# A change to a kernel

A Trainium2 kernel in raw Bass. Each change is traced through the code before it is run; then its result is given, and at the end why.

## The inputs

From the reference program:

~~~python
D_MODEL = 1024
BATCH = 1
SEQ = 256
DEPTH = 2
N_MIXERS = 2
CONV_WIDTH = 3
ATTN_GROUPS = ((128, 1), (512, 4), (2048, 16))
N_GROUPS = len(ATTN_GROUPS)
HEADS_PER_GROUP = 5
HEAD_DIM = 64
ATTN_WIDTH = N_GROUPS * HEADS_PER_GROUP * HEAD_DIM
ROPE_THETA = 10000.0
D_FF = 2816
N_EXPERTS = 8
TOP_K = 2
D_FF_EXPERT = 2816
RMS_EPS = 1e-6
N_EVEN = (DEPTH + 1) // 2
N_ODD = DEPTH // 2
GRID_W = 64
NA_HEADS = 4
SW_HEADS = 6
SW_KV_HEADS = 2
AX_HEADS = 6
AX_KV_HEADS = 2
MIX_WIDTH = (NA_HEADS + SW_HEADS + AX_HEADS) * HEAD_DIM
NA_WIN_ROWS = 8
NA_WIN_COLS = 16
SW_RADIUS = 128
BLOCK = 128
T5_BUCKETS = 32
T5_MAX_DIST = 128
FFN_HIDDEN = ((8 * D_MODEL + 3 * 256 - 1) // (3 * 256)) * 256
IN_SPLITS = (NA_HEADS * HEAD_DIM, NA_HEADS * HEAD_DIM, NA_HEADS * HEAD_DIM,
             SW_HEADS * HEAD_DIM, SW_KV_HEADS * HEAD_DIM, SW_KV_HEADS * HEAD_DIM,
             AX_HEADS * HEAD_DIM, AX_KV_HEADS * HEAD_DIM, AX_KV_HEADS * HEAD_DIM)
IN_WIDTH = sum(IN_SPLITS)
def setup_inputs(seed=0):
    out = dict(first_inputs(seed))
    for name, value in second_inputs(seed + 1).items():
        if name != "x":
            out[name + "_2"] = value
    return out
def setup_inputs(seed=0):
    import zlib
    import numpy as np
    out = dict(_drawn_inputs(seed))
    spreads = {}
    factors = {'g_attn_2': 8.0,
     'rpb_na_2': 5.952,
     'sink_sw_2': 8.0,
     't5_table_2': 7.857,
     'gq_ax_2': 8.0,
     'gk_ax_2': 8.0,
     'g_group_2': 8.0,
     'g_ffn_2': 8.0,
     'g_final_2': 5.45}
    for name, (base, spread) in spreads.items():
        noise = np.random.default_rng([zlib.crc32(name.encode()), seed]).standard_normal(out[name].shape)
        drawn = base * np.exp(spread * noise) if base else spread * noise
        out[name] = __import__('jax').numpy.asarray(drawn.astype(out[name].dtype))
    for name, factor in factors.items():
        out[name] = (out[name] * factor).astype(out[name].dtype)
    return out
~~~

## The kernel

This version passes the check below. Parts that the changes do not touch are left out, as marked.

~~~python
import math
from contextlib import ExitStack
import concourse.bass as bass
import numpy as np
from concourse import mybir
F32 = mybir.dt.float32
F32R = mybir.dt.float32r
I32 = mybir.dt.int32
U32 = mybir.dt.uint32
ALU = mybir.AluOpType
ACT = mybir.ActivationFunctionType
AXX = mybir.AxisListType.X
P = 128
S = 256
T = S // P
D = 1024
DC = D // P
F = 2816
FW = 256
STEPS = F // FW
# ... lines 21 to 25 left out
H1 = 15
HG = 5
W1 = H1 * HD
QKV1 = 3 * W1
QKV2 = 2048
H2 = 16
# ... lines 32 to 43 left out
MOD_W = 1024
MOD_SLOTS = 4
MOD_COLS, MOD_GATE = 2 * DC, DC
N_CONV_IN, N_CONV_OUT = 0, 24
N_FFN0 = 32
N_QKV1 = N_FFN0 + FFN_UNITS
N_WO1 = N_QKV1 + 24
N_MOE = N_WO1 + W1 // KR
assert N_MOE % R == 0 and N_MOE % H == 0 and FFN_UNITS % R == 0 and FFN_UNITS % H == 0
N_IN2, N_WO2, N_FFN2 = 0, 16, 24
LAYER_UNITS = N_FFN2 + FFN_UNITS
V_NORM, V_C, V_CONV, V_GA, V_GF, V_GG, V_ROWS = 0, 32, 48, 72, 88, 104, 120
C_ID, C_ONE, C_LT, C_IO, C_I8, C_FREQ, C_COS, C_SIN = 0, 128, 256, 384, 512, 520, 552, 616
C_W = 680
def ffn_order():
    order = []
    for j in range(STEPS + 2):
        if j < STEPS:
            order += [("gu", j, u) for u in range(4)]
        if j >= 2:
            order += [("down", j - 2, u) for u in range(FK)]
    return order
ORDER = ffn_order()
POS = {key: k for k, key in enumerate(ORDER)}
def mod_order():
    order = []
    for m in range(8):
        order += [(m, False, k, third) for k in range(DC) for third in range(2)]
        order += [(m, True, k, 2) for k in range(DC)]
    return order
MOD_ORDER = mod_order()
MOD_IN_CONV = MOD_GATE + MOD_COLS
# ... lines 76 to 81 stand in the diff
ROWS_NORMED = 20
HEAD_ORDER = (10, 1, 0, 11, 12, 3, 2, 13, 14, 5, 4, 15, 6, 7, 8, 9)
BIASED = [h for h in HEAD_ORDER if h < 10]
def spread(total, count, k):
    return (k + 1) * total // count - k * total // count if k < count else 0
def constants():
    c = np.zeros((P, C_W), np.float32)
    c[:, C_ID:C_ID + P] = np.eye(P)
    c[:, C_ONE:C_ONE + P] = 1.0
    c[:, C_LT:C_LT + P] = np.triu(np.ones((P, P)), 1)
    c[:, C_IO:C_IO + P] = np.arange(P)
    c[:, C_I8:C_I8 + E] = np.arange(E)
    c[:, C_FREQ:C_FREQ + 32] = np.float32(10000.0) ** (-np.arange(0, HD, 2, dtype=np.float32) / HD)
    freq = np.float32(10000.0) ** (-np.arange(0, 32, 2, dtype=np.float32) / 32)
    t = np.arange(S)
    ang = np.stack([(t // GW).astype(np.float32)[:, None] * freq, (t % GW).astype(np.float32)[:, None] * freq], 1)
    for at, f in ((C_COS, np.cos), (C_SIN, np.sin)):
        c[:, at:at + 64] = f(ang).astype(np.float32).reshape(T, P, 32).transpose(1, 0, 2).reshape(P, 64)
    q, k = np.arange(S)[:, None], np.arange(S)[None, :]
    masks = [(k <= q) & (q - k <= 128), (k <= q) & ((q - k) % 4 == 0), (k <= q) & ((q - k) % 16 == 0)]
    qc, kc = q % GW, k % GW
    start = np.clip(qc - 8, 0, GW - 16)
    masks.append((kc >= start) & (kc < start + 16))
    m = np.where(np.stack(masks), 0.0, NEG).astype(np.float32)
    m = np.ascontiguousarray(m.reshape(4, T, P, S).transpose(2, 0, 1, 3))
    rel = (S - 1) - np.arange(REL)
    n = np.abs(rel)
    nf = np.maximum(n, 8).astype(np.float32)
    large = 8 + (np.log(nf / np.float32(8)) / np.float32(math.log(16)) * 8).astype(np.int32)
    bucket = (rel > 0) * 16 + np.where(n < 8, n, np.minimum(large, 15))
    hot = np.zeros((33, REL), np.float32)
# ... lines 113 to 119 left out
def build(nc, g, out, ctx):
    def sb(name, shape, dt=F32):
        return ctx.enter_context(nc.sbuf_tensor(name, shape, dt))
    def sem(name):
        return ctx.enter_context(nc.semaphore(name))
# ... lines 125 to 130 left out
    silu_c = sb("silu_c", [P, 16])
# ... lines 132 to 136 left out
    mod_ab = sb("mod_ab", [P, 2, 2, DC])
    mod_acc = sb("mod_acc", [P, 3 * D])
    mod_in = sb("mod_in", [P, MOD_SLOTS, MOD_W])
# ... lines 140 to 145 left out
    xstat = sb("head_stats", [P, 3, T, H2])
    ale = sb("head_weights", [P, T, H2])
# ... lines 148 to 152 left out
    rwf = sb("router_in", [P, DC, E])
    rwh = sb("router_high", [P, DC, E], F32R)
    rwl = sb("router_low", [P, DC, E], F32R)
# ... lines 156 to 175 left out
    hf = ex("hT_whole", [P, DC, S])
# ... lines 177 to 179 left out
    rt = ex("router_tmp", [P, 16, T, E])
    ridx = ex("router_idx", [P, T, E], U32)
    experts.close()
    mixers_again = ExitStack()
    mixers_again.enter_context(nc.sbuf_tensor("mixer_region", [P, T * QKV1 + 16 * S + 3 * T * S + 2 * T * S + 8 * P], F32))
    ctx.enter_context(mixers_again)
    ps = ctx.enter_context(nc.psum_tensor("ps", [P, 8, 512], F32))
    ident = table[:, C_ID:C_ID + P]
    ones = table[:, C_ONE:C_ONE + P]
    scratch = nc.dram_tensor("t5_by_distance", (6, REL), F32).ap()
    rpb_rev = nc.dram_tensor("rpb_reversed", (2 * 4 * 15, 31), F32).ap()
    class Flow:
        def __init__(self, k):
            self.raw_in = [sem(f"raw_in{k}_{i}") for i in range(R)]
            self.hi = sem(f"unit_high{k}")
            self.lo = sem(f"unit_split{k}")
            self.used = sem(f"unit_used{k}")
            self.silu = sem(f"silu_done{k}")
            self.act = sem(f"act_done{k}")
            self.tr = sem(f"actT_in_psum{k}")
            self.ath = sem(f"actT_high{k}")
            self.atl = sem(f"actT_split{k}")
    fa, fb = Flow("A"), Flow("B")
    s_table, s_x, s_pos, s_hotb, s_t5 = sem("table_in"), sem("x_in"), sem("pos_in"), sem("buckets_in"), sem("t5_in")
    s_vec = [sem(f"vec_in{i}") for i in range(7)]
    s_small = [sem(f"small_in{i}") for i in range(4)]
    s_vz, s_vt, s_cols, s_sc = sem("vecs_zeroed"), sem("vecsT_in_psum"), sem("cols_ready"), sem("silu_c_ready")
    s_bz = sem("t5_in_psum")
    s_rpi, s_rpr, s_bs, s_bw = sem("rpb_in"), sem("rpb_turned"), sem("t5_in_sbuf"), sem("t5_in_dram")
    s_az, s_bias = sem("mod_cols_zeroed"), sem("mod_cols_bias_in")
    s_gz, s_gbias = sem("mod_gate_zeroed"), sem("mod_gate_bias_in")
    s_min = [sem(f"mod_in{i}") for i in range(MOD_SLOTS)]
    s_mused, s_mred, s_gred = sem("mod_unit_used"), sem("mod_cols_in_psum"), sem("mod_gate_in_psum")
    s_mga, s_mcol = sem("mod_gate_ready"), sem("mod_cols_ready")
    dch = sem("vector_chain")
    ach = sem("scalar_chain")
    s_xn, s_htp, s_hth, s_htl = sem("xn_ready"), sem("hT_in_psum"), sem("hT_high_done"), sem("hT_split")
    s_part, s_res = sem("proj_part_in_psum"), sem("residual_rows_added")
    s_sq, s_rstd, s_xna = sem("squares_summed"), sem("rstd_ready"), sem("xn_scalar_half")
    s_haf = sem("hT_whole_out")
    s_cva, s_cvd, s_cy, s_cyT = sem("conv_bc_out"), sem("conv_v_out"), sem("conv_w2_term"), sem("conv_done")
    s_qa, s_qd, s_q = sem("qkv_tile0_out"), sem("qkv_tile1_out"), sem("qkv_ready")
    s_qtp, s_qte = sem("qkT_in_psum"), sem("qkT_out")
    s_sc_ps, s_max, s_exp = sem("scores_in_psum"), sem("max_ready"), sem("exp_done")
    s_ptp, s_pte, s_pv = sem("probT_in_psum"), sem("probT_out"), sem("pv_in_psum")
    s_y, s_yTp, s_yTh, s_yTl = sem("y_ready"), sem("yT_in_psum"), sem("yT_high"), sem("yT_split")
    s_mask = sem("masks_in")
    s_bin = [sem("bias_in0"), sem("bias_in1")]
    s_al, s_ale = sem("lse_ready"), sem("lse_exp_done")
    s_rot = sem("rope_angles"), sem("rope_tables")
    s_fg, s_fgu = sem("final_gain_in"), sem("final_gain_used")
    s_now = sem("rank_gate_copied")
    s_rw, s_rwh, s_rws = sem("router_in_s"), sem("router_high_s"), sem("router_split_s")
    s_hb, s_hbe = sem("h_back_in_psum"), sem("h_tokens_ready")
    s_lg, s_le, s_lex, s_msk, s_rk, s_flag = (sem(n) for n in (
        "logits_in_psum", "top2_gap", "top2_exp", "route_masks", "ranks_in_psum", "passes_ready"))
    s_hot, s_gat, s_xeh, s_xel = sem("gather_hot_ready"), sem("gathered"), sem("xe_high"), sem("xe_split")
    s_hTp, s_hTe = sem("hotT_in_psum"), sem("hotT_out")
    s_yh, s_yl, s_scat, s_macc = sem("y_high_done"), sem("y_split"), sem("scattered"), sem("moe_added")
    s_mz = sem("moe_zeroed")
    s_fin, s_store = sem("rows_finished"), sem("stored")
    kp = lambda w: w.rearrange("(k p) n -> p k n", p=P)
    def blocks_source(w, width):
        v = kp(w)
        return lambda n: (v[:, 2 * (n % 4):2 * (n % 4) + 2, (n // 4) * width:(n // 4 + 1) * width], 2, width)
    def rows_source(w, rows=P):
        v = w.rearrange("(k p) n -> p k n", p=rows)
        return lambda n: (v[:, n, :], 1, D)
# ... lines 248 to 321 left out
    def norm_gain(m):
        at = V_NORM + 8 * m if m < 4 else (V_GA, V_GF)[(m - 4) % 2] + 8 * ((m - 4) // 2)
        return cols[:, at:at + DC]
    def split_ahead(j):
        if j <= STEPS:
            at = POS["gu", j, 3] + 1 if j < STEPS else POS["down", STEPS - 2, 0]
            return min(at + LEAD, FFN_UNITS)
# ... lines 329 to 335 left out
    def _(sp):
        sp.dma_start(table[:, :], g["c_table"]).then_inc(s_table, 16)
        mod_at, gain_gone = [0], []
        def mods(n):
            for q in range(mod_at[0], mod_at[0] + n):
                m, _, k, third = MOD_ORDER[q]
                w = mod_source(m)[0]
                if q >= MOD_SLOTS:
                    sp.wait_ge(s_mused, q - MOD_SLOTS + 1)
                if q >= MOD_BEFORE_SECOND and q % MOD_SLOTS == 0 and not gain_gone:
                    sp.wait_ge(s_fgu, 1)
                    gain_gone.append(q)
                sp.dma_start(mod_in[:, q % MOD_SLOTS, :], w[k * P:(k + 1) * P, third * MOD_W:(third + 1) * MOD_W])\
                    .then_inc(s_min[q % MOD_SLOTS], 16)
            mod_at[0] += n
        def phase(f, n0, count, src, it=0, rows=P, between=0, moe_end=0):
            for k in range(count):
                issue_unit(sp, f, n0, k, it, src(k), rows, moe_end)
                mods(spread(between, min(count, MOD_OVER_FFN), k))
# ... lines 355 to 361 left out
        mods(MOD_COLS)
        phase(fa, N_CONV_IN, 24, blocks(g["conv_w_in"][0], 512), between=MOD_IN_CONV)
        phase(fa, N_CONV_OUT, 8, rows_of(g["conv_w_out"][0]))
        phase(fa, N_FFN0, FFN_UNITS, ffn_source(g["ffn_w_gate"][0], g["ffn_w_up"][0], g["ffn_w_down"][0]),
              between=MOD_GATE + MOD_COLS)
        phase(fa, N_QKV1, 24, blocks(g["attn_w_qkv"][0], 480), between=MOD_GATE + MOD_COLS)
        phase(fa, N_WO1, W1 // KR, rows_of(g["attn_w_o"][0], KR), rows=KR)
        mods(MOD_GATE + MOD_COLS)
# ... lines 370 to 380 left out
            with sp.Fori(E, 2 * E) as it:
                experts_pass(it, it - E)
        with sp.Else():
            sp.nop()
        sp.wait_ge(s_mused, MOD_BEFORE_SECOND)
        sp.dma_start(mod_in[:, 0, :], g["final_g"].partition_broadcast(P)).then_inc(s_fg, 16)
        for l in range(2):
            n0 = l * LAYER_UNITS
            phase(fb, n0 + N_IN2, 16, lambda k: blocks(g["w_in_2"][l], 512)(4 * ORDER_IN2[k // 4] + k % 4),
                  between=MOD_GATE, moe_end=N_MOE + E * FFN_UNITS + E * FFN_UNITS * more)
            phase(fb, n0 + N_WO2, 8, rows_of(g["w_o_2"][l]))
            mods(MOD_COLS)
            phase(fb, n0 + N_FFN2, FFN_UNITS,
                  ffn_source(g["w_gu_2"][l][:, 0:F], g["w_gu_2"][l][:, F:2 * F], g["w_down_2"][l]),
                  between=MOD_GATE + (MOD_COLS if l == 0 else 0))
        sp.wait_ge(s_mused, len(MOD_ORDER))
        sp.dma_start(mod_in[:, 0, :], g["g_final_2"].partition_broadcast(P)).then_inc(s_fg, 16)
        for t in range(T):
            sp.wait_ge(s_fin, t + 1)
            sp.dma_start(out.rearrange("b (t p) d -> p (b t) d", p=P)[:, t, :], x[:, t, :]).then_inc(s_store, 16)
        sp.wait_ge(s_store, 16 * T)
    @block.gpsimd
    def _(pool):
        pool.memset(vecs, 0.0).then_inc(s_vz, 1)
        pool.wait_ge(s_vz, 1)
        rows = [(V_NORM, 32, g["norm_g"].rearrange("a b (k p) -> (a b k) p", p=P)),
                (V_C, 8, g["c"].rearrange("a (k p) -> (a k) p", p=P)),
                (V_C + 8, 8, g["c_2"].rearrange("a (k p) -> (a k) p", p=P)),
                (V_CONV, 24, g["conv_w"].rearrange("a i (k p) -> (a i k) p", p=P)),
                (V_GA, 16, g["g_attn_2"].rearrange("a (k p) -> (a k) p", p=P)),
                (V_GF, 16, g["g_ffn_2"].rearrange("a (k p) -> (a k) p", p=P)),
# ... lines 412 to 417 stand in the diff
                pool.wait_ge(s_mred, m)
# ... lines 419 to 424 stand in the diff
            pool.wait_ge(s_gz, m + 1)
            pool.dma_start(mod_acc[0:1, 2 * D:3 * D], bias[:, 2 * D:3 * D]).then_inc(s_gbias, 16)
            if m == 0:
                pool.dma_start(gains[:, :, 0, :], g["gq_ax_2"].partition_broadcast(P)).then_inc(s_small[0], 16)
                pool.dma_start(gains[:, :, 1, :], g["gk_ax_2"].partition_broadcast(P)).then_inc(s_small[1], 16)
                pool.dma_start(sinks[:, :, :], g["sink_sw_2"].partition_broadcast(P)).then_inc(s_small[2], 16)
    def mods_done(m, gate):
        return m * (MOD_COLS + MOD_GATE) + MOD_COLS + (MOD_GATE if gate else 0)
    HT = lambda s: 8 * s
    def head_list(second):
        heads = []
        if not second:
            for h in range(H1):
                heads.append((h // 2, h % 2, 8 + h // 2, h % 2, 2 * W1 + h * HD))
            return heads
        for h in range(4):
            heads.append((h // 2, h % 2, 2 + h // 2, h % 2, 512 + h * HD))
        for grp, (c0, v0) in enumerate(((4, 1280), (8, 1920))):
            for h in range(6):
                kv = h // 3
                same = kv == h % 2
                heads.append((c0 + h // 2, h % 2, c0 + 3 if same else 12 + grp, h % 2, v0 + kv * HD))
        return heads
    def key_tiles(second, qt):
        return T if second or qt else 1
    def head_order(second):
        return HEAD_ORDER if second else tuple(range(H1))
    HEADS_BEFORE = [0, H1, H1 + H2]
    YT0 = [0, 5, 9]
    TRANS = [16, 14, 14]
    TRANS_BEFORE = [0, 8, 15]
    @block.tensor
    def _(pe):
# ... lines 458 to 466 left out
        def sum_cols(m):
            pe.wait_ge(s_mused, mods_done(m, False))
            if m == 0:
                pe.wait_ge(s_cols, 1)
            for c in range(2 * DC):
                last = pe.matmul(ps[:, 7, c:c + 1], mod_acc[:, c * P:(c + 1) * P], ones[:, 0:1], start=True, stop=True)
            last.then_inc(s_mred, 1)
        def sum_gate(m):
            pe.wait_ge(s_mused, mods_done(m, True))
            for half in range(2):
                at = 2 * D + half * 512
                last = pe.matmul(ps[:, 4 + half, :], ones, mod_acc[:, at:at + 512], start=True, stop=True)
            last.then_inc(s_gred, 1)
        def normed_T(s):
            if s:
                pe.wait_ge(s_mga, s)
            for t, banks in ((0, (0, 1)), (1, (0, 1)), (0, (2,)), (1, (2,)), (0, (3,)), (1, (3,))):
                for b in banks:
# ... lines 485 to 490 left out
                    for c in (b, b + 4):
                        at = (c // 4) * S + t * P
                        last = pe.transpose(ps[:, 4 + b, at:at + P], xn[:, t, c * P:(c + 1) * P], ident)
                    if t == 1:
                        last.then_inc(s_htp, 1)
        def conv_in():
            for n in range(24):
# ... lines 498 to 505 left out
                for ci in range(4):
                    bank = 2 * (nb % 2) + ci // 2
                    dst = ps[:, bank, (ci % 2) * S:(ci % 2 + 1) * S]
                    for kk in range(2):
# ... lines 510 to 512 left out
                        last = product(pe, dst, wh, wl, hTh[:, k, :], hTl[:, k, :],
                                       start=(k == 0 and ci % 2 == 0), stop=k == DC - 1, skip_group_check=True)
# ... lines 515 to 539 left out
        def project_in(f, n0, nblocks, width, s, q0):
            for b in range(nblocks):
# ... lines 542 to 544 left out
                for kpair in range(4):
                    n = n0 + 4 * b + kpair
                    pe.wait_ge(f.lo, n + 1)
                    for t in range(T):
                        for kk in range(2):
# ... lines 550 to 552 left out
                            last = product(pe, ps[:, 2 * (b % 2) + t, 0:width],
# ... lines 554 to 556 left out
                                           start=k == 0, stop=k == DC - 1)
                    last.then_inc(f.used, 1)
        def qk_transposes(a):
# ... lines 560 to 564 left out
            for pair in range(TRANS[a] // 2):
# ... lines 566 to 568 left out
                for i in range(2):
                    c = 2 * pair + i
                    for t in range(T):
                        at = i * S + t * P
                        dst = ps[:, 4 + pair % 4, at:at + P]
# ... lines 574 to 587 left out
        def attention(a):
# ... lines 589 to 595 left out
            for p in range(pairs + 2):
# ... lines 597 to 607 left out
                for j in pair(p - 1):
# ... lines 609 to 611 left out
                    for qt in range(T):
                        for kt in range(key_tiles(second, qt)):
                            at = (qt * key_tiles(second, 0) + kt) * P
                            last = pe.transpose(ps[:, 6 + j % 2, at:at + P],
# ... lines 616 to 629 left out
        def y_transposes(a):
            w = KR if a == 0 else P
            chunks = W1 // KR if a == 0 else DC
            pe.wait_ge(s_y, a + 1)
            for pair in range(chunks // 2):
                if pair >= 4:
                    pe.wait_ge(s_yTl, 2 * YT0[a] + 2)
                for i in range(2):
                    c = 2 * pair + i
                    for t in range(T):
                        at = i * S + t * P
                        last = pe.transpose(ps[0:w, 4 + pair % 4, at:at + P], xn[:, t, c * w:(c + 1) * w], ident)
                last.then_inc(s_yTp, 1)
        def swiglu(f, n0, step0, tiles, it=0, first=(), hooks=None, gate=None):
            units, steps = FFN_UNITS * it, STEPS * it
            for j in range(STEPS + 2):
                if j < STEPS:
                    if j == 0:
                        for sm, v in first:
# ... lines 649 to 651 left out
                    for u in range(4):
                        n = n0 + POS["gu", j, u]
                        pe.wait_ge(f.lo, n + 1 + units)
                        for t in range(tiles):
                            for kk in range(2):
# ... lines 657 to 659 left out
                                last = product(pe, ps[:, gu_bank(j, tiles) + t, :],
# ... lines 661 to 663 left out
                                               start=k == 0, stop=k == DC - 1)
# ... lines 665 to 667 left out
                if 1 <= j <= STEPS:
# ... lines 669 to 672 left out
                    for t in range(tiles):
                        for kk in range(FK):
                            at = kk * S + t * P
                            last = pe.transpose(ps[:, 6, at:at + P], act[:, t, kk * P:(kk + 1) * P], ident)
# ... lines 677 to 679 left out
                if j == STEPS and gate is not None:
                    sum_gate(gate)
# ... lines 682 to 708 left out
            if gate in (1, 5):
                sum_cols(gate + 1)
# ... lines 711 to 716 left out
        project_out(fa, N_CONV_OUT, DC, P, lambda k: (s_cyT, 1))
        normed_T(1)
        first_ht = HT(1)
        swiglu(fa, N_FFN0, 0, T, gate=1)
# ... lines 721 to 731 left out
        for t in range(T):
            for c in range(DC):
# ... lines 734 to 737 left out
        for t in range(T):
            for c in range(DC):
                last = product(pe, ps[:, 7, t * E:(t + 1) * E], hTh[:, c, t * P:(t + 1) * P],
                               hTl[:, c, t * P:(t + 1) * P], rwh[:, c, :], rwl[:, c, :],
                               start=c == 0, stop=c == DC - 1)
# ... lines 743 to 752 left out
        def gather(value):
            pe.wait_ge(s_hot, value)
            for c in range(DC):
# ... lines 756 to 773 left out
        def expert(it):
# ... lines 775 to 782 left out
            swiglu(fa, N_MOE, STEPS, 1, it, first=[(s_xel, it + 1), (fa.act, STEPS + STEPS * it)],
# ... lines 784 to 798 left out
        for l in range(2):
# ... lines 800 to 813 left out
            project_out(fb, n0 + N_WO2, DC, P, lambda k: (s_yTl, 2 * YT0[1 + l] + k + 1))
            normed_T(s + 1)
            first_ht = HT(s + 1)
            swiglu(fb, n0 + N_FFN2, l * STEPS, T, gate=s + 1)
    @block.scalar
    def _(ac):
# ... lines 820 to 830 left out
        ac.activation(silu_c[:, :], cols[:, V_C:V_C + 16], ACT.Silu).then_inc(s_sc, 1)
# ... lines 832 to 843 left out
        def hT_high(s):
            ac.wait_ge(s_mcol, s + 1)
            for c in range(DC):
# ... lines 847 to 887 left out
        def attention(a, f, n_out, rows=P):
# ... lines 889 to 891 left out
            for p in range((n + 1) // 2):
                pair = range(2 * p, min(2 * p + 2, n))
                for i in pair:
# ... lines 895 to 901 left out
                    if second and h < 10 and BIASED.index(h) + 2 < 10:
                        bias_load(a, BIASED.index(h) + 2)
# ... lines 904 to 934 left out
        def yT_high(a):
            w = KR if a == 0 else P
            chunks = W1 // KR if a == 0 else DC
# ... lines 938 to 969 left out
        ac.activation(hTh[:, 0:DC, :].rearrange("p a b -> p (a b)"), cT, ACT.Copy).then_inc(s_cy, 1)
# ... lines 971 to 1002 left out
        ac.activation(ale[:, :, 0:H1], ale[:, :, 0:H1], ACT.Exp, scale=0.125).then_inc(s_ale, 1)
# ... lines 1004 to 1015 left out
        def xe_high(v):
            ac.wait_ge(s_gat, v)
            ac.activation(hTh[:, 0:DC, 0:P], ps[:, 2:4, :].rearrange("p a (c s) -> p (a c) s", c=4), ACT.Copy)\
# ... lines 1019 to 1088 left out
    def _(ve):
# ... lines 1090 to 1094 left out
        def rsqrt(v, y, b, done=None):
            link(ve.tensor_scalar(b.bitcast(I32), v.bitcast(I32), 1, None, ALU.arith_shift_right))
            link(ve.tensor_scalar(y.bitcast(I32), b.bitcast(I32), -1.0, float(0x5F3759DF), ALU.mult, ALU.add))
            for i in range(3):
                link(ve.scalar_tensor_tensor(out=b, in0=y, scalar=-0.5, in1=v, op0=ALU.mult, op1=ALU.mult))
                link(ve.tensor_tensor(b, b, y, ALU.mult))
                last = ve.scalar_tensor_tensor(out=y, in0=b, scalar=1.5, in1=y, op0=ALU.add, op1=ALU.mult)
                if i < 2 or done is None:
                    link(last)
                else:
                    last.then_inc(done[0], 1)
                    ve.wait_ge(*done)
        ve.memset(qkT[32:33, 0, 0:6], 1.0)
        ve.wait_ge(s_vt, 1)
        ve.tensor_copy(cols[:, :], ps[:, 7, 0:V_ROWS]).then_inc(s_cols, 1)
        ve.wait_ge(s_rpi, 16)
        ve.tensor_copy(qkv[0:120, 640:671], qkv[0:120, 600:631][:, ::-1]).then_inc(s_rpr, 1)
        ve.wait_ge(s_pos, 16)
        ve.wait_ge(s_table, 16)
        link(ve.tensor_copy(small[:, 98:100], small[:, 96:98].bitcast(I32)))
        sin_a, cos_a = rope_ang[:, 1, :, :], rope_ang[:, 0, :, :]
        for t in range(T):
            link(ve.tensor_scalar(cos_a[:, t, :], table[:, C_FREQ:C_FREQ + 32], small[:, 98 + t:99 + t], None, ALU.mult))
        link(ve.tensor_scalar(rope_k[:, :, :], cos_a, 1.0 / (2 * math.pi), 12582912.0, ALU.mult, ALU.add))
        link(ve.tensor_scalar(rope_k[:, :, :], rope_k[:, :, :], -12582912.0, None, ALU.add))
        c1 = 6.28125
        c2 = float(np.float32(2 * math.pi - c1).view(np.int32) & ~0xFFF)
        c2 = float(np.int32(c2).view(np.float32))
        c3 = 2 * math.pi - c1 - c2
        link(ve.scalar_tensor_tensor(out=sin_a, in0=rope_k[:, :, :], scalar=-c1, in1=cos_a, op0=ALU.mult, op1=ALU.add))
        link(ve.scalar_tensor_tensor(out=sin_a, in0=rope_k[:, :, :], scalar=-c2, in1=sin_a, op0=ALU.mult, op1=ALU.add))
        link(ve.scalar_tensor_tensor(out=sin_a, in0=rope_k[:, :, :], scalar=-c3, in1=sin_a, op0=ALU.mult, op1=ALU.add))
        link(ve.tensor_scalar(cos_a, sin_a, math.pi / 2, None, ALU.add))
        link(ve.tensor_scalar(rope_k[:, :, :], cos_a, math.pi, -2 * math.pi, ALU.is_gt, ALU.mult))
        link(ve.tensor_tensor(cos_a, cos_a, rope_k[:, :, :], ALU.add))
        ve.tensor_scalar(rope_ang[:, :, :, :], rope_ang[:, :, :, :], 3.1415925, -3.1415925, ALU.min, ALU.max)\
# ... lines 1131 to 1138 stand in the diff
                    ve.wait_ge(s_gbias, 16 * (m + 1))
                ve.wait_ge(s_min[q % MOD_SLOTS], 16 * (q // MOD_SLOTS + 1))
                if k >= 1:
                    ve.wait_ge(s_mused, q if gate else q - 1)
                acc = mod_acc[:, third * MOD_W:(third + 1) * MOD_W]
                at = k if m < 4 else DC + k
                ve.scalar_tensor_tensor(out=acc, in0=mod_in[:, q % MOD_SLOTS, :], scalar=silu_c[:, at:at + 1],
                                        in1=acc, op0=ALU.mult, op1=ALU.add).then_inc(s_mused, 1)
            mod_at[0] += n
        def mod_cols(m):
            ve.wait_ge(s_mred, m + 1)
            ve.scalar_tensor_tensor(out=mod_ab[:, m % 2, 0, :], in0=ps[:, 7, DC:2 * DC], scalar=1.0,
                                    in1=norm_gain(m), op0=ALU.add, op1=ALU.mult)
            ve.tensor_copy(mod_ab[:, m % 2, 1, :], ps[:, 7, 0:DC]).then_inc(s_mcol, 1)
        def residual(s, f=None, end=None):
            ve.wait_ge(s_mga, s + 1)
            before = ROWS_DONE[s] - PARTS
            for part in range(PARTS):
                t, half = part // 2, part % 2
                cut = slice(half * 512, (half + 1) * 512)
                src = macc[:, t, cut]
                if f is not None:
                    if part < PARTS - 1:
                        ve.wait_ge(s_part, (PARTS - 1) * PSUM_RESIDUALS.index(s) + part + 1)
                    else:
                        ve.wait_ge(f.used, end)
                    src = ps[:, part, :]
                link(ve.tensor_tensor(xn[:, t, cut], src, gate_bc[:, cut], ALU.mult))
                ve.tensor_tensor(x[:, t, cut], x[:, t, cut], xn[:, t, cut], ALU.add).then_inc(s_res, 1)
            ve.wait_ge(s_res, before + PARTS)
        def summed_rstd(before, done=None):
            ve.wait_ge(s_sq, before + PARTS)
            link(ve.scalar_tensor_tensor(out=small[:, 0:2], in0=small[:, 100:102], scalar=EPS, in1=small[:, 102:104],
                                         op0=ALU.add, op1=ALU.add))
            rsqrt(small[:, 0:2], small[:, 2:4], small[:, 4:6], done)
        def token_rstd(done):
            for t in range(T):
                ve.tensor_tensor_reduce(out=xn[:, t, :], in0=x[:, t, :], in1=x[:, t, :], scale=1.0, scalar=0.0,
                                        op0=ALU.mult, op1=ALU.add, accum_out=small[:, t:t + 1]).then_inc(dch, 1)
            chain[0] += T
            ve.wait_ge(dch, chain[0])
            link(ve.tensor_scalar(small[:, 0:2], small[:, 0:2], 1.0 / D, EPS, ALU.mult, ALU.add))
            rsqrt(small[:, 0:2], small[:, 2:4], small[:, 4:6], done)
        def norm(s, before=None):
# ... lines 1183 to 1188 left out
        def hT_low(s, whole=None, after=None):
            for c in range(DC):
# ... lines 1191 to 1194 left out
                ve.tensor_scalar(dst, ps[:, 4 + c % 4, (c // 4) * S:(c // 4 + 1) * S],
                                 mod_ab[:, s % 2, 0, c:c + 1], mod_ab[:, s % 2, 1, c:c + 1],
                                 ALU.mult, ALU.add).then_inc(s_haf, 1)
# ... lines 1198 to 1201 left out
            ve.wait_ge(s_htl, 8 * s + DC)
# ... lines 1203 to 1207 left out
        def swiglu(f, n0, step0, tiles, it=0, skip=0, hooks=None, between=0, opening=None):
            k = 0
            for j in range(STEPS + 2):
                while k < split_ahead(j):
# ... lines 1212 to 1215 left out
                    mods(spread(between, MOD_OVER_FFN, k))
# ... lines 1217 to 1232 left out
        def rotate(view_a, view_b, cs, sn, shape):
# ... lines 1234 to 1243 left out
            ve.tensor_tensor(view_b, tmp[2], tmp[3], ALU.add).then_inc(dch, 1)
            chain[0] += 2
            ve.wait_ge(dch, chain[0])
        def rope_first(part):
            for t in range(T):
                v = qkv[:, t * QKV1 + part * W1:t * QKV1 + (part + 1) * W1].rearrange("p (h a b) -> p h a b", h=H1, a=2)
                cs = rope_cs[:, 0, t, :][:, None, :].broadcast_to((P, H1, 32))
                sn = rope_cs[:, 1, t, :][:, None, :].broadcast_to((P, H1, 32))
                rotate(v[:, :, 0, :], v[:, :, 1, :], cs, sn, (P, H1, 32))
        BIN = [[0], [0]]
        def attention(a, extra=lambda i: None):
# ... lines 1255 to 1258 left out
            for i in range(n + 1):
                if i < n:
                    h = order[i]
                    slot = BIASED.index(h) % 2 if second and h < 10 else 0
                    if second and h < 10:
                        BIN[slot][0] += 64 if h < 4 else 32
                        ve.wait_ge(s_bin[slot], BIN[slot][0])
                        if h < 4:
                            link(ve.scalar_tensor_tensor(
# ... lines 1268 to 1270 left out
                                op0=ALU.mult, op1=ALU.add))
# ... lines 1272 to 1274 left out
                    for qt in range(T):
# ... lines 1276 to 1284 left out
                        ve.tensor_tensor_reduce(out=prob[:, i % 2, qt, 0:nk], in0=ps[:, 4 + i % 2, qt * S:qt * S + nk],
                                                in1=bias, scale=1.0, scalar=-3e38, op0=ALU.add, op1=ALU.max,
# ... lines 1287 to 1297 left out
        def yT_low(a):
            w = KR if a == 0 else P
            chunks = W1 // KR if a == 0 else DC
# ... lines 1301 to 1311 left out
        ve.wait_ge(s_sc, 1)
        mods(MOD_COLS)
# ... lines 1314 to 1321 left out
        mods(sum(spread(MOD_IN_CONV, 24, i) for i in range(AHEAD)))
        cT = qkv[:, 2048:4096].rearrange("p (c s) -> p c s", c=DC)
        bT = qkv[:, 0:2048].rearrange("p (c s) -> p c s", c=DC)
        vT = qkT[:, :, :].rearrange("p a b -> p (a b)")[:, 0:DC * (S + 2)].rearrange("p (c s) -> p c s", c=DC)
        ve.wait_ge(s_bw, 32)
        link(ve.memset(vT[:, :, 0:2], 0.0))
        def conv_chunks(c0):
            for tap in (2, 1, 0):
                for c in range(c0, c0 + 4):
# ... lines 1331 to 1333 left out
                    else:
                        ins = ve.scalar_tensor_tensor(out=cT[:, c, :], in0=vT[:, c, tap:tap + S], scalar=w,
                                                      in1=cT[:, c, :], op0=ALU.mult, op1=ALU.add)
# ... lines 1337 to 1341 left out
        for nb in range(6):
            while k < min(4 * (nb + 1) + LEAD, 24):
                split_low(ve, fa, N_CONV_IN + k)
                mods(spread(MOD_IN_CONV, 24, k))
# ... lines 1346 to 1361 left out
        ve.tensor_tensor(hTl[:, 0:DC, :], cT, hTh[:, 0:DC, :].bitcast(F32), ALU.subtract).then_inc(s_cyT, 1)
        lows(fa, N_CONV_OUT, AHEAD, 8)
        mod_cols(1)
        lows(fa, N_FFN0, 0, 3)
        residual(0, fa, N_FFN0)
        norm(1, 0)
        hT_low(1, after=last_two(fa, N_FFN0))
        swiglu(fa, N_FFN0, 0, T, skip=AHEAD, between=MOD_GATE + MOD_COLS)
        lows(fa, N_QKV1, 0, 3, P, 960)
        residual(1, fa, N_QKV1)
        norm(2, ROWS_DONE[0])
        mod_cols(2)
        hT_low(2, after=last_two(fa, N_QKV1, 960))
        mods(sum(spread(MOD_GATE + MOD_COLS, 24, i) for i in range(AHEAD)))
        ve.wait_ge(s_rot[1], 1)
        k = AHEAD
        for b in range(6):
            while k < min(4 * (b + 1) + LEAD, 24):
                split_low(ve, fa, N_QKV1 + k, 0, P, 960)
                mods(spread(MOD_GATE + MOD_COLS, 24, k))
                k += 1
            ve.wait_ge(fa.used, N_QKV1 + 4 * b + 4)
            ve.tensor_copy(qkv[:, QKV1 + b * 480:QKV1 + (b + 1) * 480], ps[:, 2 * (b % 2) + 1, 0:480])\
                .then_inc(s_qd, 1)
            if b in (1, 3):
                ve.wait_ge(s_qa, b + 1)
                ve.wait_ge(s_qd, b + 1)
                rope_first(b // 2)
        ve.wait_ge(s_qa, 6)
        ve.wait_ge(s_qd, 6)
        link(ve.memset(small[:, 8:9], 0.0))
        ve.memset(small[:, 9:10], 0.0).then_inc(s_q, 1)
# ... lines 1394 to 1400 stand in the diff
        mxs = xstat[:, 2, :, 0:H1].rearrange("p t (g h) -> p t g h", g=3)
        al = ale[:, :, 0:H1].rearrange("p t (g h) -> p t g h", g=3)
        sm = xstat[:, 1, :, 0:H1].rearrange("p t (g h) -> p t g h", g=3)
        top = small[:, 16:16 + T * HG].rearrange("p (t h) -> p t h", t=T)
        den = small[:, 32:32 + T * HG].rearrange("p (t h) -> p t h", t=T)
        tmp = small[:, 48:48 + T * HG].rearrange("p (t h) -> p t h", t=T)
        link(ve.tensor_tensor(top, mxs[:, :, 0, :], mxs[:, :, 1, :], ALU.max))
        link(ve.tensor_tensor(top, top, mxs[:, :, 2, :], ALU.max))
        for grp in range(3):
            last = ve.tensor_tensor(al[:, :, grp, :], mxs[:, :, grp, :], top, ALU.subtract)
        last.then_inc(s_al, 1)
        ve.wait_ge(s_ale, 1)
        link(ve.tensor_tensor(den, al[:, :, 0, :], sm[:, :, 0, :], ALU.mult))
        for grp in (1, 2):
            link(ve.tensor_tensor(tmp, al[:, :, grp, :], sm[:, :, grp, :], ALU.mult))
            link(ve.tensor_tensor(den, den, tmp, ALU.add))
        link(ve.reciprocal(den, den))
        for grp in range(3):
            ve.tensor_tensor(al[:, :, grp, :], al[:, :, grp, :], den, ALU.mult).then_inc(dch, 1)
        chain[0] += 3
        ve.wait_ge(dch, chain[0])
        def heads_out(n):
            for t in range(T):
                for b in range(2):
                    h0, h1 = 8 * b, min(8 * b + 8, n)
                    last = ve.tensor_tensor(
                        xn[:, t, h0 * HD:h1 * HD].rearrange("p (h d) -> p h d", d=HD),
                        ps[:, 2 * t + b, 0:(h1 - h0) * HD].rearrange("p (h d) -> p h d", d=HD),
                        ale[:, t, h0:h1][:, :, None].broadcast_to((P, h1 - h0, HD)), ALU.mult)
            return last
        heads_out(H1).then_inc(s_y, 1)
# ... lines 1432 to 1449 left out
        ve.tensor_tensor(rt[:, 0, :, :], rt[:, 4, :, :], rt[:, 7, :, :], ALU.add).then_inc(s_msk, 1)
        ve.memset(rt[:, 8, 0, 0:1], 0.0).then_inc(s_le, 1)
        ve.wait_ge(s_lex, 1)
        link(ve.tensor_scalar(rt[:, 9, :, 0:1], rt[:, 6, :, 0:1], 1.0, None, ALU.add))
        link(ve.reciprocal(rt[:, 9, :, 0:1], rt[:, 9, :, 0:1]))
        link(ve.tensor_tensor(rt[:, 10, :, 0:1], rt[:, 9, :, 0:1], rt[:, 6, :, 0:1], ALU.mult))
        for t in range(T):
            link(ve.tensor_scalar(rt[:, 11, t, :], rt[:, 4, t, :], rt[:, 9, t, 0:1], None, ALU.mult))
            for at in (0, E):
                link(ve.scalar_tensor_tensor(out=gts[:, t, at:at + E], in0=rt[:, 7, t, :], scalar=rt[:, 10, t, 0:1],
                                             in1=rt[:, 11, t, :], op0=ALU.mult, op1=ALU.add))
        ve.wait_ge(s_rk, 1)
        link(ve.scalar_tensor_tensor(out=rank[:, :, 0:E], in0=ps[:, 6, 0:T * E].rearrange("p (t e) -> p t e", t=T),
                                     scalar=1000.0, in1=rt[:, 0, :, :], op0=ALU.add, op1=ALU.mult))
        link(ve.tensor_scalar(rank[:, :, 0:E], rank[:, :, 0:E], -1000.0, None, ALU.add))
        link(ve.tensor_scalar(rank[:, :, E:2 * E], rank[:, :, 0:E], -float(P), None, ALU.add))
# ... lines 1466 to 1471 left out
        def xe_low(v):
            ve.wait_ge(s_xeh, v)
            ve.tensor_tensor(hTl[:, 0:DC, 0:P], ps[:, 2:4, :].rearrange("p a (c s) -> p (a c) s", c=4),
                             hTh[:, 0:DC, 0:P].bitcast(F32), ALU.subtract).then_inc(s_xel, 1)
        def add_scattered(t, value):
            ve.wait_ge(s_scat, value)
            ve.scalar_tensor_tensor(out=macc[:, t, :], in0=ps[:, 2:4, :].rearrange("p a b -> p (a b)"),
                                    scalar=now[:, 1, t:t + 1], in1=macc[:, t, :], op0=ALU.mult, op1=ALU.add)\
# ... lines 1480 to 1518 left out
        for part in range(PARTS):
            t, cut = part // 2, slice(part % 2 * 512, (part % 2 + 1) * 512)
            ve.scalar_tensor_tensor(out=x[:, t, cut], in0=x[:, t, cut], scalar=small[:, 2 + t:3 + t],
                                    in1=mod_in[:, 0, cut], op0=ALU.mult, op1=ALU.mult).then_inc(s_res, 1)
        ve.wait_ge(s_res, ROWS_NORMED)
        ve.memset(small[:, 105:106], 0.0).then_inc(s_fgu, 1)
        for l in range(2):
# ... lines 1526 to 1536 left out
            mods(sum(spread(MOD_GATE, 16, i) for i in range(AHEAD)))
# ... lines 1538 to 1542 left out
            def axial_norm_and_rope():
# ... lines 1544 to 1550 left out
                link(ve.tensor_scalar(ssx[:, 0, :], ssx[:, 0, :], 1.0 / HD, EPS, ALU.mult, ALU.add))
                rsqrt(ssx[:, 0, :], ssx[:, 1, :], ssx[:, 2, :])
                ve.wait_ge(s_small[0], 16)
                ve.wait_ge(s_small[1], 16)
                for t in range(T):
                    link(ve.tensor_tensor(ax(t), ax(t), ssx[:, 1, 8 * t:8 * t + 8][:, :, None].broadcast_to((P, 8, HD)), ALU.mult))
                    for kind, h0, h1 in ((0, 0, 6), (1, 6, 8)):
                        link(ve.tensor_tensor(ax(t)[:, h0:h1, :], ax(t)[:, h0:h1, :],
                                              gains[:, l, kind, :][:, None, :].broadcast_to((P, h1 - h0, HD)), ALU.mult))
                    v = qkv[:, t * QKV2 + 1408:t * QKV2 + 1920].rearrange("p (h x a b) -> p h x a b", x=2, a=2, b=16)
                    cs = table[:, C_COS + 32 * t:C_COS + 32 * t + 32].rearrange("p (x b) -> p x b", x=2)
                    sn = table[:, C_SIN + 32 * t:C_SIN + 32 * t + 32].rearrange("p (x b) -> p x b", x=2)
                    rotate(v[:, :, :, 0, :], v[:, :, :, 1, :], cs[:, None, :, :].broadcast_to((P, 8, 2, 16)),
                           sn[:, None, :, :].broadcast_to((P, 8, 2, 16)), (P, 8, 2, 16))
            k = AHEAD
            for b in range(4):
                while k < min(4 * (b + 1) + LEAD, 16):
                    split_low(ve, fb, n0 + N_IN2 + k)
                    mods(spread(MOD_GATE, 16, k))
                    k += 1
                ve.wait_ge(fb.used, n0 + N_IN2 + 4 * b + 4)
                c = ORDER_IN2[b]
                ve.tensor_copy(qkv[:, QKV2 + c * 512:QKV2 + (c + 1) * 512], ps[:, 2 * (b % 2) + 1, :]).then_inc(s_qd, 1)
                if b == 1:
                    axial_norm_and_rope()
            ve.wait_ge(s_qa, q0 + 4)
            ve.wait_ge(s_qd, q0 + 4)
            for grp, c in ((0, 1152), (1, 1792)):
                for t in range(T):
                    at = 2 * QKV2 + (grp * T + t) * P
                    for i in range(2):
                        last = ve.tensor_copy(qkv[:, at + i * HD:at + (i + 1) * HD],
                                              qkv[:, t * QKV2 + c + (1 - i) * HD:t * QKV2 + c + (2 - i) * HD])
# ... lines 1584 to 1590 stand in the diff
            for t in range(T):
                last = ve.tensor_scalar(ale[:, t, 0:6], xstat[:, 2, t, 4:10], -1.0, None, ALU.mult)
                link(last)
                last = ve.tensor_tensor(ale[:, t, 0:6], ale[:, t, 0:6], small[:, 20:26], ALU.add)
            last.then_inc(s_al, 1)
            ve.wait_ge(s_ale, 2 + l)
            link(ve.tensor_tensor(xstat[:, 1, :, 4:10], xstat[:, 1, :, 4:10], ale[:, :, 0:6], ALU.add))
            link(ve.reciprocal(ale[:, :, :], xstat[:, 1, :, :]))
            link(heads_out(H2))
            groups = ((0, 256), (256, 640), (640, 1024))
            for i, (c0, c1) in enumerate(groups):
                for t in range(T):
                    link(ve.tensor_tensor_reduce(out=qkT[:, 0:4, :].rearrange("p a b -> p (a b)")[:, 0:c1 - c0],
                                                 in0=xn[:, t, c0:c1], in1=xn[:, t, c0:c1], scale=1.0, scalar=0.0,
                                                 op0=ALU.mult, op1=ALU.add, accum_out=ssx[:, 0, 2 * i + t:2 * i + t + 1]))
                link(ve.tensor_scalar(ssx[:, 0, 2 * i:2 * i + 2], ssx[:, 0, 2 * i:2 * i + 2], 1.0 / (c1 - c0), EPS,
                                      ALU.mult, ALU.add))
            rsqrt(ssx[:, 0, 0:6], ssx[:, 1, 0:6], ssx[:, 2, 0:6])
            mod_cols(s + 1)
            for i, (c0, c1) in enumerate(groups):
                for t in range(T):
                    last = ve.tensor_scalar(xn[:, t, c0:c1], xn[:, t, c0:c1], ssx[:, 1, 2 * i + t:2 * i + t + 1], None,
                                            ALU.mult)
            last.then_inc(s_y, 1)
            yT_low(1 + l)
            lows(fb, n0 + N_WO2, AHEAD, 8)
            lows(fb, n0 + N_FFN2, 0, 3)
            residual(s, fb, n0 + N_FFN2)
            norm(s + 1, ROWS_NORMED if l == 0 else ROWS_DONE[5])
            hT_low(s + 1, after=last_two(fb, n0 + N_FFN2))
            swiglu(fb, n0 + N_FFN2, l * STEPS, T, skip=AHEAD, between=MOD_GATE + (MOD_COLS if l == 0 else 0))
# ... lines 1622 to 1626 left out
        for t in range(T):
            ve.scalar_tensor_tensor(out=x[:, t, :], in0=x[:, t, :], scalar=small[:, 2 + t:3 + t],
                                    in1=mod_in[:, 0, :], op0=ALU.mult, op1=ALU.mult).then_inc(s_fin, 1)
# ... lines 1630 to 1648 left out
~~~

## The check

Each version is built for the chip and then run in the instruction-level simulator with its race detector on. The run must end, and the outputs must be finite and agree with the reference within bounds. A version can fail by a data race, a semaphore race, a deadlock, NaN or inf, wrong values, a read of memory that it has not written, or a refusal by the build. The simulator fills memory that was never written with NaN and refuses most reads of bytes that still belong to an earlier tile.

## Change 1, to the kernel above

~~~diff
--- before.py
+++ after.py
@@ -76,6 +76,8 @@
 MOD_OVER_FFN = 4 + (STEPS - 1) * STEP_UNITS - 2 * FK
 MOD_BEFORE_SECOND = 5 * MOD_COLS + 4 * MOD_GATE
 ORDER_IN2 = (2, 3, 0, 1)
+POOL_MODS = [(3 * MOD_COLS + 3 * MOD_GATE, MOD_GATE + MOD_COLS), (5 * MOD_COLS + 5 * MOD_GATE, MOD_COLS),
+             (7 * MOD_COLS + 7 * MOD_GATE, MOD_COLS)]
 PARTS = 4
 PSUM_RESIDUALS = (0, 1, 2, 4, 5, 6, 7)
 ROWS_DONE = [4, 8, 12, 16, 24, 28, 32, 36]
@@ -412,6 +414,21 @@
                 (V_GG, 16, g["g_group_2"].rearrange("a (k p) -> (a k) p", p=P))]
         for i, (at, n, src) in enumerate(rows):
             pool.dma_start(vecs[at:at + n, :], src).then_inc(s_vec[i], 16)
+        def mods(first, count):
+            pool.wait_ge(s_sc, 1)
+            for q in range(first, first + count):
+                m, gate, k, third = MOD_ORDER[q]
+                if not gate and (k, third) == (0, 0):
+                    pool.wait_ge(s_bias, 16 * (m + 1))
+                if gate and k == 0:
+                    pool.wait_ge(s_gbias, 16 * (m + 1))
+                pool.wait_ge(s_min[q % MOD_SLOTS], 16 * (q // MOD_SLOTS + 1))
+                if k >= 1 or q == first:
+                    pool.wait_ge(s_mused, q if gate or q == first else q - 1)
+                acc = mod_acc[:, third * MOD_W:(third + 1) * MOD_W]
+                at = k if m < 4 else DC + k
+                pool.scalar_tensor_tensor(out=acc, in0=mod_in[:, q % MOD_SLOTS, :], scalar=silu_c[:, at:at + 1],
+                                          in1=acc, op0=ALU.mult, op1=ALU.add).then_inc(s_mused, 1)
         for m in range(8):
             bias = mod_source(m)[1]
             if m:
@@ -419,6 +436,8 @@
             pool.memset(mod_acc[:, 0:2 * D], 0.0).then_inc(s_az, 1)
             pool.wait_ge(s_az, m + 1)
             pool.dma_start(mod_acc[0:1, 0:2 * D], bias[:, 0:2 * D]).then_inc(s_bias, 16)
+            if m in (4, 5, 7):
+                mods(*POOL_MODS[(4, 5, 7).index(m)])
             if m:
                 pool.wait_ge(s_gred, m)
             pool.memset(mod_acc[:, 2 * D:3 * D], 0.0).then_inc(s_gz, 1)
@@ -1131,8 +1150,15 @@
             .then_inc(s_rot[0], 1)
         mod_at = [0]
         def mods(n):
+            skipped = 0
+            for first, count in POOL_MODS:
+                if mod_at[0] == first and n:
+                    mod_at[0] += count
+                    skipped = 1
             for q in range(mod_at[0], mod_at[0] + n):
                 m, gate, k, third = MOD_ORDER[q]
+                if skipped and q == mod_at[0]:
+                    ve.wait_ge(s_mused, q)
                 if not gate and (k, third) == (0, 0):
                     ve.wait_ge(s_bias, 16 * (m + 1))
                 if gate and k == 0:
@@ -1394,7 +1420,6 @@
         mod_cols(3)
         ve.wait_ge(s_mask, 16)
         def beside_heads(i):
-            mods(spread(MOD_GATE + MOD_COLS, H1 + 1, i))
             if 1 <= i <= AHEAD:
                 split_low(ve, fa, N_WO1 + i - 1, 0, KR)
         attention(0, beside_heads)
@@ -1584,7 +1609,6 @@
             last.then_inc(s_q, 1)
             ve.wait_ge(s_mask, 16 * (2 + l))
             def beside_heads(i):
-                mods(spread(MOD_COLS, H2 + 1, i))
                 if 1 <= i <= AHEAD:
                     split_low(ve, fb, n0 + N_WO2 + i - 1)
             attention(1 + l, beside_heads)
~~~

### Trace

1. Hunks in order.
 - Hunk 1 adds `POOL_MODS`, three (first, count) pairs over the `MOD_ORDER` unit numbers.
 - Hunk 2 adds a Pool `mods(first, count)`. It reads `mod_in`, `silu_c` and `mod_acc`, writes `mod_acc`, waits on `s_sc`, `s_bias`, `s_gbias`, `s_min` and `s_mused`, and increments `s_mused`.
 - Hunk 3 calls it at m = 4, 5, 7, between the bias DMA of the column part and the wait on `s_gred`.
 - Hunk 4 makes the Vector `mods` jump over a Pool range when `mod_at[0] == first`, and wait on `s_mused` after the jump.
 - Hunks 5 and 6 remove the Vector `mods` calls beside the heads of attention 0 and of attentions 1 and 2.

2. Numbers for hunk 1. `DC = 8`, so `MOD_COLS = 16` and `MOD_GATE = 8`. `mod_order` gives each m 24 units: 16 column units, then 8 gate units. So m covers 24m to 24m+15 for columns and 24m+16 to 24m+23 for the gate. `POOL_MODS` is (72, 24), (120, 16), (168, 16). The first pair is columns of m=3 (72..87) and gate of m=3 (88..95). The second is columns of m=5, the third columns of m=7.

3. Which units did the removed Vector calls cover? The Vector sequence before attention 0 is `mods(MOD_COLS)` for 0..15, 24 in conv-in for 16..39, `between=MOD_GATE + MOD_COLS` in FFN0 for 40..63, and 24 in the QKV1 section for 64..87. The SP queue issues the same totals. The call beside the heads of attention 0 therefore covered 88..111, the gate of m=3 and the columns of m=4. `MOD_BEFORE_SECOND` is 5·16 + 4·8 = 112, which agrees with 88 + 24. The first Pool range starts at 72, sixteen units earlier than the removed work.

4. The same count for the other two ranges. Layer l=0 does `MOD_GATE` for 112..119, and its removed call covered 120..135, which is (120, 16). FFN2 of l=0 does 24 units, 136..159. Layer l=1 does the gate 160..167, and its removed call covered 168..183, which is (168, 16). Both of these agree with the removed calls; only the first pair does not.

5. Can the Vector reach `mod_at[0] == 72` exactly? QKV1 starts at 64 with `mods(sum(spread(MOD_GATE + MOD_COLS, 24, i) for i in range(AHEAD)))`. `spread(24, 24, i)` is 1 for each i, so this does AHEAD units. The value of `AHEAD` stands in a left-out line. With 3, say, it does 64, 65 and 66, then each loop trip calls `mods(1)`: k=3 does 67, and k=7 does 71. At k=8 `mod_at[0]` is 72. Any AHEAD up to 8 arrives at 72 the same way.

6. The call at k=8, run by hand: `mod_at[0] == first and n` holds with first 72 and n 1, so `mod_at[0]` becomes 96 and `skipped = 1`. The later pairs start at 120 and 168 and do not match. The loop then takes q = 96, and its first instruction is `ve.wait_ge(s_mused, q)`, a wait for 96. The Vector has incremented `s_mused` for units 0 to 71, so the value can be at most 72 without help. Only Pool can supply 73 to 96.

7. When does Pool run units 72..95? They are called under `if m in (4, 5, 7)` with m = 4. In that trip the code first has `pool.wait_ge(s_mred, m)`, a wait for 4, then the memset with `s_az`, then the bias DMA, and only after that `mods(*POOL_MODS[0])`. So Pool starts unit 72 only after `s_mred` is 4.

8. Who takes `s_mred` to 4? The printed increment is in `sum_cols(m)`: `last.then_inc(s_mred, 1)`, one per m, so the fourth is `sum_cols(3)`. It opens with `pe.wait_ge(s_mused, mods_done(m, False))`, and `mods_done(3, False)` is 3·24 + 16 = 88. Units 72..87 must be finished before TensorE sums them, and these are units that Pool now holds.

9. The cycle closes. Pool waits for `s_mred >= 4`; TensorE gives that after `s_mused >= 88`; `s_mused` stands at 72 because 72..87 are in Pool's program behind that very wait. Vector stands in front of unit 96 waiting for `s_mused >= 96`. Could another printed line raise `s_mused`? Its increments are only in the two `mods` functions. SP does not rescue it either: unit 76 waits for `s_mused >= 73`, so SP stops there and with it the weights behind it.

10. Can the order escape by Pool reaching m=4 early? Pool at m=3 needs `s_mred >= 3`, which `sum_cols(2)` gives at `s_mused >= 64`, and `s_gred >= 3`, which `sum_gate(2)` gives at 72. Both values are attainable, but where TensorE issues `sum_gate(2)` is left out. Whether Pool stops there or at m=4, it does not run unit 72. No schedule avoids this, since each instruction stream is fixed and the waits form a loop.

11. The remaining new code, briefly. `pool.scalar_tensor_tensor` takes `mod_in`, `silu_c` and `mod_acc`, all allocated with `sb`, so no PSUM operand reaches GpSimd, which by the Trainium skill's page "PSUM — Partial Sum Buffer" cannot touch PSUM. `silu_c` is written before `s_sc`, which Pool waits on.

12. Ordering between the engines on `mod_acc`. Pool's first unit waits `s_mused >= q`, so all earlier Vector units have completed. Within Pool, a unit with k >= 1 waits for q (gate) or q-1 (columns, where the two thirds alternate), so the previous write of the same third has landed. For 120 and 168 the Vector's next unit waits for `s_mused >= q` after its jump, q being 136 and 184, which orders it behind Pool. Those two ranges also find their m equal to Pool's loop m, so memset and bias precede them.

13. Does the gate of m=3 in Pool's call at m=4 find its bias? `s_gbias >= 64` is met by the gate DMA of trip m=3. That would be sound, but the columns of m=3 in the same call are the part that cannot precede `s_mred >= 4`.

14. Weighing. The only certain fault is the first `POOL_MODS` pair: it starts at 72 where the removed work started at 88, so columns 3 are placed behind a wait that needs columns 3 already summed. It is met in the QKV1 section, well before any output is produced. The new Pool operands and the other two ranges hold up as printed. The forecast is that Vector, TensorE, Pool and SP all stop and the run deadlocks.

Verdict before the run: it deadlocks (chance of passing: 3 in 100).

### Result

The version was refused by the build.

~~~text
ValueError: I-2452: Engine Pool is invalid for TensorScalarPtr instruction. Must be DVE. A scalar_tensor_tensor runs only on the Vector engine (DVE), and the compiler refuses the program. Use nc.vector.scalar_tensor_tensor
  line 121, in program: build(nc, g, out, ctx)
  line 404, in build: @block.gpsimd
  line 440, in _: mods(*POOL_MODS[(4, 5, 7).index(m)])
  line 430, in mods: pool.scalar_tensor_tensor(out=acc, in0=mod_in[:, q % MOD_SLOTS, :], scalar=silu_c[:, at:at + 1],
~~~

## Trying a fix

The message names `TensorScalarPtr` on engine Pool: `pool.scalar_tensor_tensor` in change 1's new Pool `mods`, reached through `mods(*POOL_MODS[(4, 5, 7).index(m)])`, is a form only the Vector engine has. Step 11 checked the operands' memory, not the operation. Pool must form product and sum otherwise: `tensor_tensor` with `silu_c` broadcast along the row, the product kept in the slot, a wait, then the add. Swapping the engine back would undo the change. The build stops before steps 6 to 9's deadlock can show, so it is mended too: the first `POOL_MODS` pair must start at 4·16 + 3·8 = 88, where the removed calls began, instead of 72. No other printed Pool line uses `scalar_tensor_tensor`.

~~~diff
--- before.py
+++ after.py
@@ -77,5 +77,5 @@
 MOD_BEFORE_SECOND = 5 * MOD_COLS + 4 * MOD_GATE
 ORDER_IN2 = (2, 3, 0, 1)
-POOL_MODS = [(3 * MOD_COLS + 3 * MOD_GATE, MOD_GATE + MOD_COLS), (5 * MOD_COLS + 5 * MOD_GATE, MOD_COLS),
+POOL_MODS = [(4 * MOD_COLS + 3 * MOD_GATE, MOD_GATE + MOD_COLS), (5 * MOD_COLS + 5 * MOD_GATE, MOD_COLS),
              (7 * MOD_COLS + 7 * MOD_GATE, MOD_COLS)]
 PARTS = 4
@@ -214,4 +214,5 @@
     s_mused, s_mred, s_gred = sem("mod_unit_used"), sem("mod_cols_in_psum"), sem("mod_gate_in_psum")
     s_mga, s_mcol = sem("mod_gate_ready"), sem("mod_cols_ready")
+    s_mprod = sem("mod_product_ready")
     dch = sem("vector_chain")
     ach = sem("scalar_chain")
@@ -415,4 +416,5 @@
         for i, (at, n, src) in enumerate(rows):
             pool.dma_start(vecs[at:at + n, :], src).then_inc(s_vec[i], 16)
+        products = [0]
         def mods(first, count):
             pool.wait_ge(s_sc, 1)
@@ -428,6 +430,10 @@
                 acc = mod_acc[:, third * MOD_W:(third + 1) * MOD_W]
                 at = k if m < 4 else DC + k
-                pool.scalar_tensor_tensor(out=acc, in0=mod_in[:, q % MOD_SLOTS, :], scalar=silu_c[:, at:at + 1],
-                                          in1=acc, op0=ALU.mult, op1=ALU.add).then_inc(s_mused, 1)
+                unit = mod_in[:, q % MOD_SLOTS, :]
+                pool.tensor_tensor(unit, unit, silu_c[:, at:at + 1].broadcast_to((P, MOD_W)), ALU.mult)\
+                    .then_inc(s_mprod, 1)
+                products[0] += 1
+                pool.wait_ge(s_mprod, products[0])
+                pool.tensor_tensor(acc, acc, unit, ALU.add).then_inc(s_mused, 1)
         for m in range(8):
             bias = mod_source(m)[1]
~~~

Both Pool instructions become two-input SBUF operations, and `s_mused` rises only after the add, so SP cannot refill a slot early. With 88, `s_mred` reaches 4 from Vector's units 72 to 87 before Pool needs it, and Vector jumps from 88 to 112, 120 to 136 and 168 to 184. Risks are the two-dimensional broadcast, one more semaphore, and left-out TensorE waits that may order the sums differently. These are modest beside the two closed faults. Chance of passing: 83 in 100.

The patched version passed the check.

The run confirms that the patched version builds and passes the simulator's race and value checks; it was not run on a chip. The patch cures both faults and leaves 56 units on Pool, as many as change 1 put there: 88 to 95, 120 to 135 and 168 to 183 stay, while 96 to 111 take the place of 72 to 87, which go back to Vector. It gives up the fused update: each unit now takes two Pool instructions with a wait between, and overwrites its `mod_in` slot. The start at 88 was run only together with the new operations, so neither hunk is proven alone.

## Why change 1 failed

What decides is the builder's rule, taken from the message: an operation belongs to certain engines, whatever memory its operands lie in. Before the change these updates were issued by `ve`, the engine that has the fused form, so the rule was met. For the hidden second fault the rule is that an engine must not hold work behind a wait which that same work has to satisfy. In the code before the change, units 72 to 87 were on the Vector queue, outside Pool's wait for `s_mred`.

The trace in hindsight. Step 11 left a gap, though what it states about the operands is true. It took up `pool.scalar_tensor_tensor` and checked only memory: the operands are allocated with `sb`, so no PSUM reaches GpSimd. Whether GpSimd may issue that op at all was assumed. In the printed parts of the kernel before the change every `scalar_tensor_tensor` is on `ve`, and the Pool block shows only `memset`, waits and DMAs, so the op was new to that engine; with the builder's engine rule this was decidable before the run. Step 14's "The new Pool operands and the other two ranges hold up as printed" rests on the same gap. Its "The only certain fault is the first `POOL_MODS` pair" is false for the same reason, and so are its forecast that the run deadlocks and the verdict: the build refused the version, so no run took place.

The second fault, found in steps 2 to 9, is inferred from the printed lines; the value of `AHEAD` and parts of TensorE's program are left out, and no run showed it.

To carry over. When a change moves an op to another engine's queue, check first that the builder allows that instruction on that engine, apart from whether its operands' memory is reachable; a refusal at build comes before any deadlock among the waits.
